# A change to a kernel

A Trainium2 kernel in Tile for eight cores. Each change is traced through the code before it is run; then its result is given, and at the end why.

## The inputs

From the reference program:

~~~python
D_MODEL = 1024
BATCH = 1
SEQ = 256
DEPTH = 2
HEAD_DIM = 128
N_Q_HEADS = 8
N_KV_HEADS = 2
Q_PER_KV = N_Q_HEADS // N_KV_HEADS
ATTN_WIDTH = N_Q_HEADS * HEAD_DIM
KV_WIDTH = N_KV_HEADS * HEAD_DIM
WINDOW = 128
BLOCK = 128
ROPE_THETA = 10000.0
D_RNN = D_MODEL
N_RNN_BLOCKS = 8
RNN_BLOCK_W = D_RNN // N_RNN_BLOCKS
CONV_W = 4
LRU_C = 8.0
N_IN = ATTN_WIDTH + 2 * KV_WIDTH + 2 * D_RNN + 2 * D_MODEL
SPLITS = [ATTN_WIDTH,
          ATTN_WIDTH + KV_WIDTH,
          ATTN_WIDTH + 2 * KV_WIDTH,
          ATTN_WIDTH + 2 * KV_WIDTH + D_RNN,
          ATTN_WIDTH + 2 * KV_WIDTH + 2 * D_RNN,
          ATTN_WIDTH + 2 * KV_WIDTH + 2 * D_RNN + D_MODEL]
N_GROUPS = 4
EXPERTS_PER_GROUP = 8
N_EXPERTS = N_GROUPS * EXPERTS_PER_GROUP
TOP_K = 2
D_EXPERT = 512
MOE_BLOCK = 128
ALPHA = (2 * DEPTH) ** 0.25
BETA = (8 * DEPTH) ** -0.25
LN_EPS = 1e-5
kernel_name = "hybrid_gqa_rglru_hmoe_encoder"
~~~

The reference program's inputs, by name, type and shape, before any split over the cores:

~~~text
x: bfloat16 [1, 256, 1024]
w_in: bfloat16 [2, 1024, 5632]
w_sink: bfloat16 [2, 8]
w_conv: bfloat16 [2, 4, 1024]
b_conv: bfloat16 [2, 1024]
w_rec_gate: bfloat16 [2, 2, 8, 128, 128]
b_rec_gate: bfloat16 [2, 2, 1024]
w_in_gate: bfloat16 [2, 2, 8, 128, 128]
b_in_gate: bfloat16 [2, 2, 1024]
lru_lambda: bfloat16 [2, 2, 1024]
w_attn_o: bfloat16 [2, 1024, 1024]
w_rnn_o: bfloat16 [2, 1024, 1024]
w_out: bfloat16 [2, 1024, 1024]
ln_g: bfloat16 [2, 2, 1024]
ln_b: bfloat16 [2, 2, 1024]
w_router_group: bfloat16 [2, 1024, 4]
b_router_group: bfloat16 [2, 4]
w_router_expert: bfloat16 [2, 1024, 32]
b_router_expert: bfloat16 [2, 32]
w_exp_gate: bfloat16 [2, 32, 1024, 512]
w_exp_up: bfloat16 [2, 32, 1024, 512]
w_exp_down: bfloat16 [2, 32, 512, 1024]
~~~

## The kernel

This version passes the check below.

~~~python
import ml_dtypes
import numpy as np
from concourse import mybir
import concourse.bass as bass
EX = ("core_a", "core_b", "hbm")
ALPHA = float(4 ** 0.25)
EPS = 1e-5
CAP = 64
def input_shard_spec():
    return {
        "w_sink": (None, EX),
        "w_conv": (None, None, EX),
        "b_conv": (None, EX),
        "w_rec_gate": (None, None, EX, None, None),
        "b_rec_gate": (None, None, EX),
        "w_in_gate": (None, None, EX, None, None),
        "b_in_gate": (None, None, EX),
        "lru_lambda": (None, None, EX),
        "w_attn_o": (None, None, EX),
        "w_rnn_o": (None, None, EX),
        "w_out": (None, EX, None),
        "w_exp_gate": (None, EX, None, None),
        "w_exp_up": (None, EX, None, None),
        "w_exp_down": (None, EX, None, None),
    }
def _tables():
    p = np.arange(128)
    inv = 10000.0 ** (-np.arange(0, 128, 2, dtype=np.float64) / 128)
    ang = np.arange(256)[None, :] * inv[:, None]
    eye = np.eye(128)
    tri = (p[:, None] < p[None, :]).astype(np.float64)
    sel = np.zeros((128, 128))
    sel[:4] = np.repeat(np.eye(4), 32, 1)
    dm = np.tile(np.eye(32), (4, 4)) / 1024
    f = np.concatenate([np.cos(ang), np.sin(ang)], 1)
    h = np.concatenate([eye, tri, sel, dm, np.roll(eye, 64, 1)], 1)
    return f.astype(np.float32), h.astype(ml_dtypes.bfloat16)
def kernel(tc, ins, outs):
    nc = tc.nc
    bf, f32, i32 = mybir.dt.bfloat16, mybir.dt.float32, mybir.dt.int32
    AF, OP, AX = mybir.ActivationFunctionType, mybir.AluOpType, mybir.AxisListType
    G = [list(range(8))]
    ftab, htab = _tables()
    ftab_d = nc.inline_tensor(ftab, name="ftab")
    htab_d = nc.inline_tensor(htab, name="htab")
    V, S, P, T = nc.vector, nc.scalar, nc.gpsimd, nc.tensor
    with tc.sbuf_pool(name="const", bufs=1) as cp, tc.sbuf_pool(name="ew", bufs=1) as ew, \
            tc.sbuf_pool(name="work", bufs=1) as wk, tc.sbuf_pool(name="xch", bufs=1) as xp, \
            tc.psum_pool(name="ps", bufs=8) as pp:
        def psum(shape=(128, 512), dt=f32):
            return pp.tile(list(shape), dt, name="ps", tag="ps", bufs=7)
        pid = nc.sync.partition_id()
        ET = mybir.EngineType
        ms = tc.manual_schedule(engines={ET.PE, ET.Activation, ET.DVE, ET.SP})
        ms.__enter__()
        kvg = pid // 4
        hist = []
        DEP = mybir.DependencyInfo(mybir.DependencyClass.Sync, mybir.DependencyReason.DATA)
        pend = []
        state = {"defer": False, "gate": None, "depth": 2.4}
        def wload(out, in_, cost=0.8):
            if state["defer"]:
                pend.append((out, in_, cost))
                return
            d = nc.sync.dma_start(out=out, in_=in_)
            if state["gate"] is not None:
                tc.add_manual_dep(d.ins, state["gate"].ins.name, DEP, reason="load window")
                state["gate"] = None
            acc = 0.0
            for c_, p_ in reversed(hist):
                if acc >= state["depth"]:
                    tc.add_manual_dep(d.ins, p_.ins.name, DEP, reason="bounded queue")
                    break
                acc += c_
            hist.append((cost, d))
        def pump(n, gate=None):
            state["gate"] = gate
            for _ in range(min(n, len(pend))):
                wload(*pend.pop(0))
            state["gate"] = None
        xin = wk.tile([128, 2, 1024], bf, name="xin", tag="w4", bufs=2)
        ht = cp.tile([128, 640], bf, name="ht")
        maskb = cp.tile([128, 2, 256], bf, name="maskb")
        rows = cp.tile([22, 128], bf, name="rows")
        lnr = [wk.tile([4, 4, 256], bf, name=f"lnr{i}", tag="w2", bufs=9) for i in range(2)]
        ft = cp.tile([128, 512], f32, name="ft")
        xown = wk.tile([128, 256], bf, name="xown")
        skb = cp.tile([128, 2], bf, name="skb")
        xv = ins["x"][0].rearrange("(b p) d -> p b d", p=128)
        nc.scalar.dma_start(out=ht[:, 0:128], in_=htab_d[:, 0:128])
        nc.scalar.dma_start(out=xin[:, 0], in_=xv[:, 0])
        nc.scalar.dma_start(out=xin[:, 1], in_=xv[:, 1])
        for r0, r1, nm in ((0, 8, "w_conv"), (8, 10, "b_conv"), (10, 14, "b_rec_gate"), (14, 18, "b_in_gate"), (18, 22, "lru_lambda")):
            src = ins[nm][:]
            nc.scalar.dma_start(out=rows[r0:r1, :], in_=src if nm == "b_conv" else src.rearrange("l t p -> (l t) p"))
        nc.gpsimd.dma_start(out=skb[:], in_=ins["w_sink"][:].rearrange("l o -> o l").broadcast_to([128, 2]))
        ident, tri, swp = ht[:, 0:128], ht[:, 128:256], ht[:, 512:640]
        cosT, sinT = ft[:, 0:256], ft[:, 256:512]
        wrb = [wk.tile([128, 8, 36], bf, name="wrb0", tag="w2", bufs=9), cp.tile([128, 8, 36], bf, name="wrb1")]
        brb = cp.tile([1, 2, 36], bf, name="brb")
        JOFF = {"xr": 1536, "q": 0, "yr": 2560, "ga": 3584, "gr": 4608}
        wz, wgt, wao, wro, wout = {}, {}, {}, {}, {}
        def load_mix(l):
            wv = ins["w_in"][l].rearrange("(k p) f -> p k f", p=128)
            def lz(n):
                t = wk.tile([128, 8, 128], bf, name=f"wz_{n}", tag=f"wz_{n}")
                if n in ("k", "v"):
                    off = kvg * 128 + (1024 if n == "k" else 1280)
                else:
                    off = pid * 128 + JOFF[n]
                wload(t[:], wv[:, :, bass.ds(off, 128)], 1.46)
                wz[l, n] = t
            def lo(nm, dct):
                t = wk.tile([128, 8, 128], bf, name=nm, tag=nm)
                wload(t[:], ins[nm][l].rearrange("(p k) f -> p k f", p=128))
                dct[l] = t
            lz("q")
            lz("k")
            if l == 0:
                wload(ft[0:64, :], ftab_d[:, :], 0.38)
                wload(ht[:, 128:640], htab_d[:, 128:640], 0.38)
            lz("xr")
            lz("v")
            g = wk.tile([128, 4, 128], bf, name="wgt", tag="wgt")
            wload(g[:, 0:2, :], ins["w_rec_gate"][l, :, 0].rearrange("t c d -> c t d"), 0.36)
            wload(g[:, 2:4, :], ins["w_in_gate"][l, :, 0].rearrange("t c d -> c t d"), 0.36)
            wgt[l] = g
            lz("yr")
            lo("w_attn_o", wao)
            lz("ga")
            lz("gr")
            if l == 1:
                load_router(1)
            lo("w_rnn_o", wro)
            t = wk.tile([128, 1024], bf, name="wout", tag="wout")
            wload(t[:], ins["w_out"][l])
            wout[l] = t
        wg, wu, wd = {}, {}, {}
        def load_exp(l):
            for e in range(4):
                for nm, dct in (("w_exp_gate", wg), ("w_exp_up", wu)):
                    t = ew.tile([128, 8, 512], bf, name="ewt", tag="ewt", bufs=12)
                    src = ins[nm][l, e].rearrange("(k p) f -> p k f", p=128)
                    for q in range(4):
                        wload(t[:, q * 2:q * 2 + 2, :], src[:, q * 2:q * 2 + 2, :])
                    dct[l, e] = t
                t = ew.tile([128, 4, 1024], bf, name="ewt", tag="ewt", bufs=12)
                src = ins["w_exp_down"][l, e].rearrange("(k p) f -> p k f", p=128)
                for q in range(4):
                    wload(t[:, q, :], src[:, q, :])
                wd[l, e] = t
        def load_router(l):
            wload(wrb[l][:, :, 0:4], ins["w_router_group"][l].rearrange("(c p) f -> p c f", p=128), 0.45)
            wload(wrb[l][:, :, 4:36], ins["w_router_expert"][l].rearrange("(c p) f -> p c f", p=128), 0.45)
        load_mix(0)
        state["defer"] = True
        load_exp(0)
        state["defer"] = False
        pump(1)
        for nm, i in (("ln_g", 0), ("ln_b", 1)):
            nc.sync.dma_start(out=lnr[i][:], in_=ins[nm][:].rearrange("l i (q c) -> q (l i) c", q=4))
            pump(1)
        xo = ins["x"][0][bass.ds(pid * 32, 32), :].rearrange("t (q c) -> q t c", q=4)
        for q in range(4):
            nc.sync.dma_start(out=xown[q * 32:(q + 1) * 32, :], in_=xo[q])
            pump(1)
        load_router(0)
        nc.sync.dma_start(out=brb[:, :, 0:4], in_=ins["b_router_group"][:].unsqueeze(0))
        pump(1)
        nc.sync.dma_start(out=brb[:, :, 4:36], in_=ins["b_router_expert"][:].unsqueeze(0))
        pump(len(pend))
        onesb = cp.tile([128, 128], bf, name="onesb")
        V.memset(onesb[:], 1.0)
        one1 = cp.tile([1, 32], f32, name="one1")
        P.memset(one1[:], 1.0)
        P.memset(maskb[:], 0.0)
        P.affine_select(out=maskb[:, 0], in_=maskb[:, 0], compare_op=OP.is_ge, fill=-1e30, base=128, pattern=[[-1, 256]], channel_multiplier=1)
        P.affine_select(out=maskb[:, 1], in_=maskb[:, 1], compare_op=OP.is_ge, fill=-1e30, base=0, pattern=[[1, 256]], channel_multiplier=-1)
        iot = cp.tile([128, 256], f32, name="iot")
        P.iota(iot[:], [[1, 256]], base=-1000, channel_multiplier=0, allow_small_or_imprecise_dtypes=True)
        dum = cp.tile([1, 8], f32, name="dum")
        P.memset(dum[:], 1.0)
        wcd = cp.tile([1, 8], f32, name="wcd")
        P.iota(wcd[0:1, 0:4], [[1, 4]], base=12, channel_multiplier=0, allow_small_or_imprecise_dtypes=True)
        P.memset(wcd[0:1, 4:8], 100.0)
        wps = pp.tile([128, 512], f32, name="wps", tag="wps", bufs=1)
        def warm(n):
            for _ in range(n):
                T.matmul(wps[:, 0:128], onesb[:], onesb[:], start=True, stop=True)
        def preload(fn):
            return S.activation(dum[:, 4:5], dum[:, 0:1], fn)
        xT0 = wk.tile([128, 8, 256], bf, name="xT0", tag="w4", bufs=2)
        eyef = cp.tile([128, 128], f32, name="eyef")
        dmf = cp.tile([128, 128], f32, name="dmf")
        epsb = cp.tile([128, 1], f32, name="epsb")
        par = cp.tile([128, 22], f32, name="par")
        bhalf = cp.tile([128, 8], f32, name="bhalf")
        spw = cp.tile([128, 8, 4], f32, name="spw")
        sp4 = cp.tile([128, 2, 4], f32, name="sp4")
        skf = cp.tile([128, 4], f32, name="skf")
        wrf = cp.tile([128, 2, 8, 36], f32, name="wrf")
        brf = cp.tile([1, 2, 36], f32, name="brf")
        lnt = cp.tile([128, 2, 4, 256], bf, name="lnt")
        dg = cp.tile([128, 2, 4, 128], bf, name="dg")
        lam = par[:, 18:22]
        def setup_x():
            warm(28)
            preload(AF.Exp)
            for b in range(2):
                pt = psum((128, 1024), bf)
                ptv = pt[:].rearrange("p (c t) -> p c t", c=8)
                for c in range(8):
                    T.transpose(ptv[:, c, :], xin[:, b, c * 128:(c + 1) * 128], ident)
                V.tensor_copy(xT0[:, 0:4, b * 128:(b + 1) * 128], ptv[:, 0:4, :])
                S.copy(xT0[:, 4:8, b * 128:(b + 1) * 128], ptv[:, 4:8, :])
            P.tensor_copy(eyef[:], ident)
            P.memset(epsb[:], EPS)
        def setup_par():
            pr = psum((128, 1024), bf)
            T.transpose(pr[:, 0:22], rows[:, :], ident[0:22, 0:22])
            V.tensor_copy(par[:], pr[:, 0:22])
            V.tensor_scalar(spw[:, 1], lam, -1.0, None, op0=OP.mult)
            V.tensor_tensor(spw[:, 1], spw[:, 1], lam, op=OP.min)
            S.activation(spw[:, 2], spw[:, 1], AF.Exp)
            V.tensor_scalar_mul(bhalf[:], par[:, 10:18], 0.5)
            for j in range(4):
                S.mul(dg[:, 0, j], ident, par[:, j:j + 1])
        def setup_sp():
            V.tensor_scalar_add(spw[:, 3], spw[:, 2], 2.0)
            V.reciprocal(spw[:, 4], spw[:, 3])
            P.tensor_scalar(spw[:, 0], lam, -1.0, 0.0, op0=OP.mult, op1=OP.max)
            P.tensor_tensor(spw[:, 4], spw[:, 4], spw[:, 2], op=OP.mult)
            P.tensor_tensor(spw[:, 5], spw[:, 4], spw[:, 4], op=OP.mult)
            P.tensor_scalar(spw[:, 6], spw[:, 5], 1.0 / 13, 1.0 / 11, op0=OP.mult, op1=OP.add)
            for cf in (9, 7, 5, 3, 1):
                P.tensor_tensor(spw[:, 6], spw[:, 6], spw[:, 5], op=OP.mult)
                P.tensor_scalar(spw[:, 6], spw[:, 6], 1.0 / cf, None, op0=OP.add)
            P.tensor_tensor(spw[:, 6], spw[:, 6], spw[:, 4], op=OP.mult)
            P.tensor_scalar(spw[:, 6], spw[:, 6], 2.0, None, op0=OP.mult)
            P.tensor_tensor(spw[:, 6], spw[:, 6], spw[:, 0], op=OP.add)
            P.tensor_scalar(sp4[:, 0], spw[:, 6], 4.0, None, op0=OP.mult)
            P.tensor_scalar(sp4[:, 1], spw[:, 6], -4.0, None, op0=OP.mult)
            P.tensor_copy(skf[:, 0:2], skb[:])
            P.tensor_scalar(skf[:, 2:4], skb[:], -1.0, None, op0=OP.mult)
        def setup_pool():
            P.tensor_copy(dmf[:], ht[:, 384:512])
            for j in range(4):
                P.tensor_scalar(dg[:, 1, j], ident, par[:, 4 + j:5 + j], None, op0=OP.mult)
        def setup_late():
            S.copy(wrf[:, 0], wrb[0][:])
            S.copy(brf[:], brb[:])
        xres = xown
        B = {}
        for n in ("ao", "ro", "mx", "y"):
            B[0, n] = B[1, n] = xp.tile([128, 8, 256], bf, name=f"x_{n}")
        B[0, "x1"] = B[1, "x1"] = xp.tile([128, 8, 256], bf, name="x_x1")
        B[0, "g"] = B[1, "g"] = xp.tile([128, 2, 4], f32, name="x_g")
        B[0, "x2"] = xp.tile([128, 8, 256], bf, name="x_x2")
        xTv = lambda k: xT0[:, k, :]
        B[1, "x2"] = B[1, "x1"]
        with tc.collective(replica_groups=G, shared_outs=[t[:] for t in {id(t): t for t in B.values()}.values()], sems=14) as cc:
            sems = iter(cc.sems)
            def xchg(dst, src, **kw):
                s = next(sems)
                inc = cc.remote_dma_broadcast_einops(dst, src, remote_sem=s, **kw)
                cc.wait_inc(s, inc, acquire=[dst])
            zlast = [None]
            def zmm(l, n):
                ps = psum()
                for k in range(8):
                    zlast[0] = T.matmul(ps[:, 0:256], wz[l, n][:, k, :], xTv(k), start=k == 0, stop=k == 7)
                return ps[:, 0:256]
            def layernorm(l, i, sump, xr_, name):
                pre = wk.tile([128, 256], f32, name="ln_pre", tag="ln_pre")
                sq = wk.tile([128, 256], bf, name="ln_sq", tag="ln_sq")
                st = wk.tile([128, 8], f32, name="ln_st", tag="ln_st")
                V.scalar_tensor_tensor(pre[:], xr_[:], ALPHA, sump, op0=OP.mult, op1=OP.add, accum_out=st[:, 0:1])
                S.activation(sq[:], pre[:], AF.Square, accum_out=st[:, 1:2])
                ps = psum()
                warm(16 if i == 0 else 8)
                T.matmul(ps[:, 0:2], dmf[:], st[:, 0:2], start=True, stop=True)
                warm(26 if i == 0 else 10)
                V.tensor_copy(st[:, 2:4], ps[:, 0:2])
                V.scalar_tensor_tensor(st[:, 4:5], st[:, 2:3], st[:, 2:3], st[:, 3:4], op0=OP.mult, op1=OP.subtract)
                S.activation(st[:, 5:6], st[:, 4:5], AF.Sqrt, scale=-1.0, bias=epsb[:])
                li = l * 2 + i
                V.scalar_tensor_tensor(pre[:], pre[:], st[:, 2:3], lnt[:, 0, li, :], op0=OP.subtract, op1=OP.mult)
                V.reciprocal(st[:, 6:7], st[:, 5:6])
                y = wk.tile([128, 256], f32, name=name, tag=name)
                yb = wk.tile([128, 256], bf, name=name + "b", tag=name + "b")
                if i == 0:
                    V.scalar_tensor_tensor(y[:], pre[:], st[:, 6:7], lnt[:, 1, li, :], op0=OP.mult, op1=OP.add)
                    w_x1 = S.copy(yb[:], y[:])
                    if l == 1:
                        pump(3, w_x1)
                else:
                    V.scalar_tensor_tensor(yb[:], pre[:], st[:, 6:7], lnt[:, 1, li, :], op0=OP.mult, op1=OP.add)
                    if l == 0:
                        V.scalar_tensor_tensor(y[:], pre[:], st[:, 6:7], lnt[:, 1, li, :], op0=OP.mult, op1=OP.add)
                return y, yb
            def colsplit(buf, lhs, rhs, n, scale):
                for s2_ in range(4):
                    pm = psum()
                    for c in range(2):
                        for i in range(n):
                            for q in range(4):
                                T.matmul(pm[q * 32:(q + 1) * 32, c * 256:(c + 1) * 256], lhs(i, s2_ * 2 + c), rhs(i, q), start=i == 0, stop=i == n - 1,
                                         tile_position=(0, q * 32))
                    dst = buf[:, s2_ * 2:s2_ * 2 + 2, :]
                    src = pm[:].rearrange("p (c f) -> p c f", c=2)
                    if s2_ % 2 == 0:
                        V.tensor_scalar_mul(dst, src, scale)
                    else:
                        last = S.mul(dst, src, scale)
                return last
            def sum8(buf):
                ps = psum()
                for r in range(8):
                    T.matmul(ps[:, 0:256], ident, buf[:, r, :], start=r == 0, stop=r == 7)
                return ps[:, 0:256]
            for l in range(2):
                if l == 0:
                    setup_x()
                isq = float(128 ** -0.5)
                qk = wk.tile([128, 2, 256], bf, name="qk", tag="qk")
                rp = wk.tile([128, 2, 2, 256], bf, name="rp", tag="w2", bufs=9)
                def rope_mul(i, zz):
                    V.tensor_tensor(rp[:, i, 0], zz, cosT, op=OP.mult)
                    V.tensor_tensor(rp[:, i, 1], zz, sinT, op=OP.mult)
                prq = psum()
                def rope_add(i):
                    T.matmul(prq[:, i * 256:(i + 1) * 256], ident, rp[:, i, 0], start=True, stop=False)
                    T.matmul(prq[:, i * 256:(i + 1) * 256], swp, rp[:, i, 1], start=False, stop=True)
                zq = zmm(l, "q")
                if l == 0:
                    setup_par()
                    V.tensor_copy(ft[64:128, 0:256], ft[0:64, 0:256])
                    V.tensor_scalar(ft[64:128, 256:512], ft[0:64, 256:512], -1.0, None, op0=OP.mult)
                rope_mul(0, zq)
                zk = zmm(l, "k")
                rope_add(0)
                rope_mul(1, zk)
                S.copy(qk[:, 0], prq[:, 0:256])
                pss = psum()
                xrs = wk.tile([128, 260], bf, name="xrs", tag="xrs")
                P.memset(xrs[:, 0:2], 0.0)
                P.memset(xrs[:, 258:260], 0.0)
                def scores():
                    for b in range(2):
                        T.matmul(pss[:, b * 256:(b + 1) * 256], ident, maskb[:, b, :], start=True, stop=False)
                        T.matmul(pss[:, b * 256:(b + 1) * 256], qk[:, 0, b * 128:(b + 1) * 128], qk[:, 1, :], start=False, stop=True)
                if l == 0:
                    rope_add(1)
                    S.copy(qk[:, 1], prq[:, 256:512])
                    scores()
                    zx = zmm(l, "xr")
                else:
                    zx = zmm(l, "xr")
                    rope_add(1)
                    S.copy(qk[:, 1], prq[:, 256:512])
                    scores()
                S.copy(xrs[:, 2:258], zx)
                if l == 0:
                    setup_sp()
                pcv = psum()
                for j in range(4):
                    T.matmul(pcv[:, 0:256], dg[:, l, j], xrs[:, j:j + 256], start=j == 0, stop=j == 3)
                zv = zmm(l, "v")
                sm = wk.tile([128, 8, 2], f32, name="sm", tag="sm")
                V.tensor_reduce(sm[:, 0, :], pss[:].rearrange("p (b k) -> p b k", b=2), axis=AX.X, op=OP.max)
                V.tensor_scalar(sm[:, 1, :], sm[:, 0, :], -isq, skf[:, 2 + l:3 + l], op0=OP.mult, op1=OP.min)
                xc = wk.tile([128, 256], bf, name="xc", tag="xc")
                vT = wk.tile([128, 256], bf, name="vT", tag="vT")
                S.activation(xc[:], pcv[:, 0:256], AF.Identity, bias=par[:, 8 + l:9 + l])
                pe_ = wk.tile([128, 2, 256], f32, name="pe", tag="w2", bufs=9)
                V.tensor_copy(vT[:], zv)
                for b in range(2):
                    S.activation(pe_[:, b], pss[:, b * 256:(b + 1) * 256], AF.Exp, bias=sm[:, 1, b:b + 1], scale=isq, accum_out=sm[:, 2, b:b + 1])
                S.activation(sm[:, 3, :], sm[:, 1, :], AF.Exp, bias=skf[:, l:l + 1])
                tr = wk.tile([128, 4, 256], f32, name="tr", tag="w4", bufs=2)
                pgs_ = [psum(), psum()]
                for g in range(4):
                    T.matmul(pgs_[g // 2][:, (g % 2) * 256:(g % 2) * 256 + 256], wgt[l][:, g, :], xc[:], start=True, stop=True)
                pv = psum((128, 1024), bf)
                for b in range(2):
                    T.transpose(pv[:, b * 128:(b + 1) * 128], vT[:, b * 128:(b + 1) * 128], ident)
                vs = wk.tile([128, 2, 128], bf, name="vs", tag="vs")
                V.tensor_copy(vs[:], pv[:, 0:256].rearrange("p (b d) -> p b d", b=2))
                def gate(g):
                    ci = (0 if g < 2 else 4) + l * 2 + g % 2
                    S.activation(tr[:, g], pgs_[g // 2][:, (g % 2) * 256:(g % 2) * 256 + 256], AF.Tanh, bias=bhalf[:, ci:ci + 1], scale=0.5)
                aa = wk.tile([128, 2, 256], f32, name="aa", tag="w2", bufs=9)
                tl = wk.tile([128, 2, 256], f32, name="tl", tag="w2", bufs=9)
                a2 = tr[:, 0:2]
                uu = tr[:, 2:4]
                hh = wk.tile([128, 2, 256], f32, name="hh", tag="w2", bufs=9)
                def decay(d):
                    sc = l * 2 + d
                    S.activation(aa[:, d], tr[:, d], AF.Exp, bias=sp4[:, 1, sc:sc + 1], scale=sp4[:, 1, sc:sc + 1])
                    S.activation(tl[:, d], tr[:, d], AF.Tanh, bias=sp4[:, 0, sc:sc + 1], scale=sp4[:, 0, sc:sc + 1])
                gate(0)
                V.tensor_tensor(sm[:, 4, :], sm[:, 2, :], sm[:, 3, :], op=OP.add)
                V.reciprocal(sm[:, 5, :], sm[:, 4, :])
                pb = wk.tile([128, 2, 256], bf, name="pb", tag="pb")
                for b in range(2):
                    V.tensor_scalar(pb[:, b], pe_[:, b], sm[:, 5, b:b + 1], None, op0=OP.mult)
                zy = zmm(l, "yr")
                ptt = psum((128, 1024), bf)
                for kb in range(2):
                    for b in range(2):
                        T.transpose(ptt[:, kb * 256 + b * 128:kb * 256 + (b + 1) * 128], pb[:, b, kb * 128:(kb + 1) * 128], ident)
                pT = wk.tile([128, 2, 256], bf, name="pT", tag="pT")
                gate(1)
                decay(0)
                V.tensor_tensor(a2[:, 0], aa[:, 0], aa[:, 0], op=OP.mult)
                for kb in range(2):
                    V.tensor_copy(pT[:, kb], ptt[:, kb * 256:(kb + 1) * 256])
                V.scalar_tensor_tensor(tl[:, 0], a2[:, 0], 1.0, tl[:, 0], op0=OP.add, op1=OP.mult)
                po = psum()
                for kb in range(2):
                    T.matmul(po[:, 0:256], vs[:, kb, :], pT[:, kb, :], start=kb == 0, stop=kb == 1)
                ao = wk.tile([128, 256], bf, name="ao", tag="ao")
                w_ao = V.tensor_copy(ao[:], po[:, 0:256])
                if l == 1:
                    pump(4, w_ao)
                xchg(B[l, "ao"][:], ao[:], repeat="R (l k) d -> S (R l) k d", sizes={"k": 8})
                decay(1)
                gate(2)
                gate(3)
                V.tensor_tensor(a2[:, 1], aa[:, 1], aa[:, 1], op=OP.mult)
                V.scalar_tensor_tensor(tl[:, 1], a2[:, 1], 1.0, tl[:, 1], op0=OP.add, op1=OP.mult)
                for d in range(2):
                    S.activation(tl[:, d], tl[:, d], AF.Sqrt)
                yr = wk.tile([128, 256], f32, name="yr", tag="yr")
                y2 = wk.tile([128, 256], f32, name="y2", tag="y2")
                tg = wk.tile([128, 2, 256], f32, name="tg", tag="w2", bufs=9)
                V.tensor_copy(yr[:], zy)
                P.tensor_tensor(y2[:], yr[:], yr[:], op=OP.mult)
                P.tensor_scalar(y2[:], y2[:], 0.044715, 1.0, op0=OP.mult, op1=OP.add)
                P.tensor_tensor(y2[:], y2[:], yr[:], op=OP.mult)
                S.activation(y2[:], y2[:], AF.Tanh, scale=float(np.sqrt(2 / np.pi)))
                for d in range(2):
                    V.scalar_tensor_tensor(uu[:, d], tr[:, 2 + d], 1.0, xc[:], op0=OP.add, op1=OP.mult)
                V.scalar_tensor_tensor(uu[:, 0], uu[:, 0], 0.5, tl[:, 0], op0=OP.mult, op1=OP.mult)
                V.tensor_tensor_scan(hh[:, 0, :], aa[:, 0, :], uu[:, 0, :], 0.0, op0=OP.mult, op1=OP.add)
                V.scalar_tensor_tensor(uu[:, 1], uu[:, 1], 0.5, tl[:, 1], op0=OP.mult, op1=OP.mult)
                V.tensor_tensor_scan(hh[:, 1, ::-1], aa[:, 1, ::-1], uu[:, 1, ::-1], 0.0, op0=OP.mult, op1=OP.add)
                V.scalar_tensor_tensor(yr[:], y2[:], 1.0, yr[:], op0=OP.add, op1=OP.mult)
                V.tensor_tensor(hh[:, 0], hh[:, 0], hh[:, 1], op=OP.add)
                ro = wk.tile([128, 256], bf, name="ro", tag="ro")
                w_ro = V.scalar_tensor_tensor(ro[:], hh[:, 0], 0.5, yr[:], op0=OP.mult, op1=OP.mult)
                if l == 1:
                    pump(6, w_ro)
                xchg(B[l, "ro"][:], ro[:], repeat="R (l k) d -> S (R l) k d", sizes={"k": 8})
                zgs = [zmm(l, "ga"), zmm(l, "gr")]
                for i in range(2):
                    S.activation(tg[:, i], zgs[i], AF.Tanh, scale=0.5)
                mg = y2
                mgb = wk.tile([128, 256], bf, name="mgb", tag="mgb")
                py = [psum(), psum()]
                def proj(i):
                    w, n = ((wao, "ao"), (wro, "ro"))[i]
                    for k in range(8):
                        T.matmul(py[i][:, 0:256], w[l][:, k, :], B[l, n][:, k, :], start=k == 0, stop=k == 7)
                if l == 0:
                    setup_pool()
                proj(0)
                V.scalar_tensor_tensor(mg[:], tg[:, 0], 1.0, py[0][:, 0:256], op0=OP.add, op1=OP.mult)
                warm(42)
                proj(1)
                V.scalar_tensor_tensor(tg[:, 1], tg[:, 1], 1.0, py[1][:, 0:256], op0=OP.add, op1=OP.mult)
                V.tensor_tensor(mgb[:], mg[:], tg[:, 1], op=OP.add)
                warm(14)
                pmx = wk.tile([128, 8, 256], bf, name="pmx", tag="w4", bufs=2)
                w_mx = colsplit(pmx, lambda i, r: mgb[:, r * 32:(r + 1) * 32], lambda i, q: wout[l][:, q * 256:(q + 1) * 256], 1, 0.5)
                xchg(B[l, "mx"][:], pmx[:], rearrange="R p S f -> S p R f")
                preload(AF.Sqrt)
                if l == 0:
                    setup_late()
                    for g in range(2):
                        for hf in range(2):
                            pln = psum()
                            T.matmul(pln[:], ht[0:4, 256:384], lnr[g][:, hf * 2:hf * 2 + 2, :].rearrange("p a c -> p (a c)"), start=True, stop=True)
                            S.copy(lnt[:, g, hf * 2:hf * 2 + 2, :], pln[:].rearrange("p (a c) -> p a c", a=2))
                else:
                    S.copy(wrf[:, 1], wrb[1][:])
                warm(40 if l else 30)
                if l == 1:
                    pump(6, w_mx)
                x1, x1b = layernorm(l, 0, sum8(B[l, "mx"]), xres, "x1")
                if l == 0:
                    state["defer"] = True
                    load_mix(1)
                    state["defer"] = False
                    pump(6)
                preload(AF.Exp)
                xchg(B[l, "x1"][:], x1b[:], repeat="R (k l) d -> S (R l) k d", sizes={"k": 8})
                px1 = psum()
                for c in range(2):
                    T.transpose(px1[:, c * 128:(c + 1) * 128], x1[:, c * 128:(c + 1) * 128], eyef[:])
                x1T = wk.tile([128, 2, 128], f32, name="x1T", tag="x1T")
                V.tensor_copy(x1T[:], px1[:, 0:256].rearrange("p (c t) -> p c t", c=2))
                pl = psum()
                for c in range(8):
                    T.matmul(pl[0:32, 0:36], x1T[:, c % 2, (c // 2) * 32:(c // 2 + 1) * 32], wrf[:, l, c, :], start=c == 0, stop=False)
                T.matmul(pl[0:32, 0:36], one1[:], brf[:, l, :], start=False, stop=True)
                lg = wk.tile([32, 36], f32, name="lg", tag="lg")
                rt = wk.tile([32, 16], f32, name="rt", tag="rt")
                ge = wk.tile([32, 8], f32, name="ge", tag="ge")
                em = wk.tile([32, 32], f32, name="em", tag="em")
                pe2 = wk.tile([32, 32], f32, name="pe2", tag="pe2")
                V.tensor_copy(lg[:], pl[0:32, 0:36])
                V.tensor_reduce(rt[:, 0:1], lg[:, 0:4], axis=AX.X, op=OP.max)
                V.tensor_scalar_mul(rt[:, 1:2], rt[:, 0:1], -1.0)
                S.activation(ge[:, 0:4], lg[:, 0:4], AF.Exp, bias=rt[:, 1:2], accum_out=rt[:, 2:3])
                V.tensor_scalar(ge[:, 4:8], lg[:, 0:4], rt[:, 0:1], -1e30, op0=OP.is_lt, op1=OP.mult)
                V.tensor_tensor(em[:].rearrange("p (g e) -> p g e", g=4), lg[:, 4:36].rearrange("p (g e) -> p g e", g=4),
                                ge[:, 4:8].unsqueeze(2).broadcast_to([32, 4, 8]), op=OP.add)
                V.max(rt[:, 8:16], em[:])
                V.tensor_scalar_mul(rt[:, 3:4], rt[:, 8:9], -1.0)
                S.activation(pe2[:], em[:], AF.Exp, bias=rt[:, 3:4])
                V.scalar_tensor_tensor(em[:], em[:], rt[:, 9:10], pe2[:], op0=OP.is_ge, op1=OP.mult, accum_out=rt[:, 4:5])
                V.tensor_tensor(rt[:, 5:6], rt[:, 4:5], rt[:, 2:3], op=OP.mult)
                V.reciprocal(rt[:, 6:7], rt[:, 5:6])
                gt = wk.tile([32, 32], f32, name="gt", tag="gt")
                w_g = V.tensor_scalar(gt[:], em[:], rt[:, 6:7], 0.5, op0=OP.mult, op1=OP.mult)
                if l == 1:
                    pump(len(pend), w_g)
                xchg(B[l, "g"][:], gt[:], rearrange="R (h l) (S e) -> S (R l) h e", sizes={"h": 2})
                warm(52 if l else 64)
                Gm = B[l, "g"]
                mk = wk.tile([128, 2, 4], bf, name="mk", tag="mk")
                V.tensor_scalar(mk[:], Gm[:], 0.0, None, op0=OP.is_gt)
                pk = psum()
                T.matmul(pk[:, 0:4], tri, mk[:, 0, :], start=True, stop=True)
                T.matmul(pk[:, 4:8], onesb[:], mk[:, 0, :], start=True, stop=False)
                T.matmul(pk[:, 4:8], tri, mk[:, 1, :], start=False, stop=True)
                T.matmul(pk[:, 8:12], onesb[:], mk[:, 0, :], start=True, stop=False)
                T.matmul(pk[:, 8:12], onesb[:], mk[:, 1, :], start=False, stop=True)
                rk = wk.tile([128, 2, 4], f32, name="rk", tag="rk")
                V.scalar_tensor_tensor(rk[:].rearrange("p h e -> p (h e)"), mk[:].rearrange("p h e -> p (h e)"), -1000.0, pk[:, 0:8], op0=OP.mult, op1=OP.add)
                cnt = wk.tile([128, 8], i32, name="cnt", tag="cnt")
                sel = wk.tile([128, 2, 4, CAP], bf, name="sel", tag="sel")
                slg = wk.tile([128, 2, 4, CAP], bf, name="slg", tag="slg")
                for h in range(2):
                    V.tensor_tensor(sel[:, h], iot[:, 0:CAP].unsqueeze(1).broadcast_to([128, 4, CAP]),
                                    rk[:, h, :].unsqueeze(2).broadcast_to([128, 4, CAP]), op=OP.is_equal)
                    P.tensor_tensor(slg[:, h], sel[:, h], Gm[:, h, :].unsqueeze(2).broadcast_to([128, 4, CAP]), op=OP.mult)
                cd = wk.tile([1, 16], f32, name="cd", tag="cd")
                xe = wk.tile([128, 8, 4 * CAP], bf, name="xe", tag="w4", bufs=2)
                for pr_ in range(2):
                    for c4 in range(2):
                        px = psum()
                        for c in range(4):
                            k = c4 * 4 + c
                            for h in range(2):
                                T.matmul(px[:, c * 128:(c + 1) * 128], B[l, "x1"][:, k // 2 * 2 + h, k % 2 * 128:(k % 2 + 1) * 128],
                                         sel[:, h, pr_ * 2:pr_ * 2 + 2].rearrange("p e s -> p (e s)"), start=h == 0, stop=h == 1)
                        (S.copy if c4 else V.tensor_copy)(xe[:, c4 * 4:c4 * 4 + 4, pr_ * 128:(pr_ + 1) * 128], px[:].rearrange("p (c s) -> p c s", c=4))
                    if pr_ == 0:
                        V.scalar_tensor_tensor(cd[0:1, 0:4], pk[0:1, 8:12], float(CAP), wcd[0:1, 0:4], op0=OP.is_gt, op1=OP.mult, accum_out=cd[0:1, 8:9])
                        V.scalar_tensor_tensor(cd[0:1, 4:8], pk[0:1, 8:12], 128.0, wcd[0:1, 4:8], op0=OP.is_gt, op1=OP.mult, accum_out=cd[0:1, 9:10])
                        V.tensor_copy(cnt[:, 0:4], pk[:, 8:12])
                        V.tensor_tensor(cd[0:1, 10:11], cd[0:1, 8:9], cd[0:1, 9:10], op=OP.add)
                        V.tensor_scalar(cd[0:1, 11:12], cd[0:1, 10:11], 20.0, -1000.0, op0=OP.is_gt, op1=OP.mult)
                        V.scalar_tensor_tensor(cd[0:1, 11:12], cd[0:1, 10:11], -10.0, cd[0:1, 11:12], op0=OP.add, op1=OP.add)
                        V.scalar_tensor_tensor(cnt[0:1, 4:5], cd[0:1, 10:11], 1.0, cd[0:1, 11:12], op0=OP.min, op1=OP.max)
                ov = wk.tile([128, 4], f32, name="ov", tag="ov")
                V.tensor_scalar(ov[:], pk[:, 8:12], float(CAP), None, op0=OP.is_gt)
                sgT = wk.tile([128, 2, 8, 2, 16], bf, name="sgT", tag="sgT")
                def gates_T():
                    pst = psum((128, 1024), bf)
                    for pr_ in range(2):
                        for h in range(2):
                            T.transpose(pst[:, (pr_ * 2 + h) * 128:(pr_ * 2 + h + 1) * 128],
                                        slg[:, h, pr_ * 2:pr_ * 2 + 2, :].rearrange("p e s -> p (e s)"), ident)
                    for pr_ in range(2):
                        V.tensor_copy(sgT[:, pr_].rearrange("p r h l -> p h r l"),
                                      pst[:, pr_ * 256:(pr_ + 1) * 256].rearrange("p (h r l) -> p h r l", h=2, r=8))
                part = wk.tile([128, 8, 256], bf, name="part", tag="w4", bufs=2)
                def experts(e):
                    hid = wk.tile([128, 4, 128], bf, name="hid", tag="hid", bufs=4)
                    th = wk.tile([128, 4, 128], f32, name="th", tag="w2", bufs=9)
                    pgs = []
                    for w in (wg, wu):
                        pg_ = psum()
                        pgv = pg_[:, 0:4 * CAP].rearrange("p (j s) -> p j s", j=4)
                        for j in range(4):
                            for k in range(8):
                                T.matmul(pgv[:, j, :], w[l, e][:, k, j * 128:(j + 1) * 128], xe[:, k, e * CAP:(e + 1) * CAP], start=k == 0, stop=k == 7)
                        pgs.append(pgv)
                    S.activation(th[:, :, 0:CAP], pgs[0], AF.Tanh, scale=0.5)
                    V.scalar_tensor_tensor(th[:, :, 0:CAP], th[:, :, 0:CAP], 1.0, pgs[0], op0=OP.add, op1=OP.mult)
                    V.tensor_tensor(hid[:, :, 0:CAP], th[:, :, 0:CAP], pgs[1], op=OP.mult)
                    return hid
                def down_mm(pr_):
                    pds = [psum(), psum()]
                    for j in range(4):
                        for hf in range(2):
                            for i in range(2):
                                T.matmul(pds[hf][i * 64:(i + 1) * 64, :], hids[pr_ * 2 + i][:, j, 0:CAP], wd[l, pr_ * 2 + i][:, j, hf * 512:(hf + 1) * 512],
                                         start=j == 0, stop=j == 3)
                    return pds
                def down_ev(pr_, pds):
                    if pr_ == 0:
                        yh = [wk.tile([128, 2, 256], bf, name=n_, tag=n_) for n_ in ("pb", "pT")]
                    else:
                        yt = wk.tile([128, 4, 256], bf, name="yt", tag="w2", bufs=9)
                        yh = [yt[:, 0:2], yt[:, 2:4]]
                    for hf in range(2):
                        (V.tensor_copy if hf == 0 else S.copy)(yh[hf][:, :, :] if pr_ == 0 else yh[hf], pds[hf][:].rearrange("p (q f) -> p q f", q=2))
                    return yh
                def xsel(rks, gts, base, E=V):
                    s2 = wk.tile([128, 2, 64], bf, name="s2", tag="s2")
                    g2 = wk.tile([128, 2, 128], bf, name="g2", tag="g2")
                    for h in range(2):
                        V.tensor_scalar(s2[:, h, :], iot[:, base:base + 64], rks[h], None, op0=OP.is_equal)
                    for h in range(2):
                        E.tensor_scalar(g2[:, h, :].rearrange("p (d s) -> p d s", d=2), s2[:, h, :].unsqueeze(1).broadcast_to([128, 2, 64]), gts[h], None, op0=OP.mult)
                    return s2, g2
                def xgather(s2, bk, tx):
                    x2 = wk.tile([128, 8, 64], bf, name="x2e", tag=tx)
                    for c4 in range(2):
                        px_ = bk[:, c4 * 256:(c4 + 1) * 256]
                        for c in range(4):
                            k = c4 * 4 + c
                            for h in range(2):
                                T.matmul(px_[:, c * 64:(c + 1) * 64], B[l, "x1"][:, k // 2 * 2 + h, k % 2 * 128:(k % 2 + 1) * 128], s2[:, h, :],
                                         start=h == 0, stop=h == 1)
                        S.copy(x2[:, c4 * 4:c4 * 4 + 4, :], px_.rearrange("p (c s) -> p c s", c=4))
                    return x2
                def xgate(g2, bk, tg_):
                    gT = wk.tile([128, 8, 2, 16], bf, name="gT", tag=tg_)
                    pt_ = bk.bitcast(bf)
                    for h in range(2):
                        T.transpose(pt_[:, h * 128:(h + 1) * 128], g2[:, h, :], ident)
                    S.copy(gT[:].rearrange("p r h l -> p h r l"), pt_[:, 0:256].rearrange("p (h r l) -> p h r l", h=2, r=8))
                    return gT
                class Extra:
                    def __init__(self, e, prep, b0, b1):
                        self.e, self.b0, self.b1 = e, b0, b1
                        self.x2, self.gT = prep
                    def gate_up(self):
                        pgu = []
                        for wi, w in enumerate((wg, wu)):
                            pg_ = self.b0[:, wi * 256:(wi + 1) * 256]
                            for k in range(8):
                                for i in range(2):
                                    T.matmul(pg_[i * 64:(i + 1) * 64, :], self.x2[:, k, :], w[l, self.e][:, k, i * 256:(i + 1) * 256], start=k == 0, stop=k == 7,
                                             tile_position=(0, i * 64))
                            pgu.append(pg_)
                        th = wk.tile([128, 512], f32, name="th", tag="w2", bufs=9)
                        self.hf = wk.tile([128, 256], bf, name="hidx", tag="w2", bufs=9)
                        S.activation(th[:, 0:256], pgu[0], AF.Tanh, scale=0.5)
                        V.scalar_tensor_tensor(th[:, 0:256], th[:, 0:256], 1.0, pgu[0], op0=OP.add, op1=OP.mult)
                        V.tensor_tensor(self.hf[:], th[:, 0:256], pgu[1], op=OP.mult)
                    def turn(self):
                        pt2 = self.b0.bitcast(bf)
                        for j in range(2):
                            T.transpose(pt2[:, j * 128:(j + 1) * 128], self.hf[:, j * 128:(j + 1) * 128], ident)
                        self.hT = wk.tile([128, 4, 64], bf, name="hTx", tag="w2", bufs=9)
                        V.tensor_copy(self.hT[:].rearrange("p (i j) s -> p j i s", i=2), pt2[:, 0:256].rearrange("p (j i s) -> p j i s", j=2, i=2))
                    def down(self):
                        self.y = wk.tile([128, 512], bf, name="y_", tag="w2", bufs=9)
                        for j in range(4):
                            for i in range(2):
                                T.matmul(self.b1[i * 64:(i + 1) * 64, :], self.hT[:, j, :], wd[l, self.e][:, j, i * 512:(i + 1) * 512], start=j == 0, stop=j == 3,
                                         tile_position=(0, i * 64))
                        V.tensor_copy(self.y[:, 0:256], self.b1[:, 0:256])
                        S.copy(self.y[:, 256:512], self.b1[:, 256:512])
                    def back(self, out, r, q, start, stop=True):
                        r0, c0 = q // 2 * 64, q % 2 * 256
                        T.matmul(out, self.gT[r0:r0 + 64, r].rearrange("p h l -> p (h l)"), self.y[r0:r0 + 64, c0:c0 + 256],
                                 start=start, stop=stop, tile_position=(r0, q * 32))
                hids, ys, pms = [], [], []
                def comb(i, stop):
                    for r in range(8):
                        for q in range(4):
                            T.matmul(pms[r // 2][q * 32:(q + 1) * 32, r % 2 * 256:(r % 2 + 1) * 256], sgT[:, i, r].rearrange("p h l -> p (h l)"),
                                     ys[i][q // 2][:, q % 2], start=i == 0 and r % 2 == 0, stop=stop, tile_position=(0, q * 32))
                def moe(extra):
                    x_ = Extra(extra, (x2p, gTp), xb[:], pds1[0][:]) if extra is not None else None
                    ys[1:] = [down_ev(1, pds1)]
                    if x_:
                        x_.gate_up()
                        comb2(0, False)
                        comb2(1, False)
                        x_.turn()
                        comb2(2, False)
                        x_.down()
                        comb2(3, False)
                    for s2_ in range(4):
                        pm = pms[s2_]
                        if not x_:
                            comb2(s2_, True)
                        else:
                            for c in range(2):
                                for q in range(4):
                                    x_.back(pm[q * 32:(q + 1) * 32, c * 256:(c + 1) * 256], s2_ * 2 + c, q, False, c == 1)
                        (S.copy if s2_ % 2 else V.tensor_copy)(part[:, s2_ * 2:s2_ * 2 + 2, :], pm[:].rearrange("p (c f) -> p c f", c=2))
                def comb2(s2_, last):
                    for c in range(2):
                        r = s2_ * 2 + c
                        for q in range(4):
                            T.matmul(pms[s2_][q * 32:(q + 1) * 32, c * 256:(c + 1) * 256], sgT[:, 1, r].rearrange("p h l -> p (h l)"),
                                     ys[1][q // 2][:, q % 2], start=False, stop=last and c == 1, tile_position=(0, q * 32))
                def overflow(e, base):
                    s2_, g2_ = xsel([rk[:, h, e:e + 1] for h in range(2)], [Gm[:, h, e:e + 1] for h in range(2)], base)
                    prep = xgather(s2_, xb[:], "yr"), xgate(g2_, xb[:], "xc")
                    x_ = Extra(e, prep, xb[:], pds1[0][:])
                    x_.gate_up()
                    x_.turn()
                    x_.down()
                    for s2_ in range(4):
                        for c in range(2):
                            for q in range(4):
                                x_.back(pms[s2_][q * 32:(q + 1) * 32, c * 256:(c + 1) * 256], s2_ * 2 + c, q, True)
                        dst = part[:, s2_ * 2:s2_ * 2 + 2, :]
                        V.tensor_tensor(dst, dst, pms[s2_][:].rearrange("p (c f) -> p c f", c=2), op=OP.add)
                eng3 = (ET.PE, ET.Activation, ET.DVE)
                for e in range(3):
                    hids.append(experts(e))
                    if e == 0:
                        gates_T()
                        rx = wk.tile([128, 2, 6], f32, name="rx", tag="rx")
                        for h in range(2):
                            V.scalar_tensor_tensor(rx[:, h, 0:4], rk[:, h, :], 1.0, ov[:], op0=OP.mult, op1=OP.mult, accum_out=rx[:, h, 4:5])
                            V.scalar_tensor_tensor(rx[:, h, 0:4], Gm[:, h, :], 1.0, ov[:], op0=OP.mult, op1=OP.mult, accum_out=rx[:, h, 5:6])
                        s2p, g2p = xsel([rx[:, h, 4:5] for h in range(2)], [rx[:, h, 5:6] for h in range(2)], 64, P)
                    if e == 1:
                        xb = psum()
                        code = nc.values_load(cnt[0:1, 4:5], engines=eng3, min_val=0, max_val=5)
                        x2p = xgather(s2p, xb[:], "y2")
                gTp = xgate(g2p, xb[:], "gT")
                pds0 = down_mm(0)
                ys.append(down_ev(0, pds0))
                if l == 0:
                    pms[:] = [psum() for _ in range(4)]
                    comb(0, False)
                hids.append(experts(3))
                if l == 1:
                    pms[:] = [psum() for _ in range(4)]
                    comb(0, False)
                pds1 = down_mm(1)
                for _ in range(4):
                    T.matmul(wps[:], onesb[:], ht[:, 0:512], start=True, stop=True)
                for arm in tc.Switch({g: code for g in eng3}, 6):
                    moe(arm - 2 if arm >= 2 else None)
                    if arm == 1:
                        for e in range(4):
                            ce = nc.values_load(cnt[0:1, e:e + 1], engines=eng3, min_val=0, max_val=256)
                            with tc.If({g: ce for g in eng3} if False else ce > CAP):
                                overflow(e, 64)
                                with tc.If(ce > 128):
                                    overflow(e, 128)
                                    overflow(e, 192)
                if l == 0:
                    state["defer"] = True
                    load_exp(1)
                    state["defer"] = False
                xchg(B[l, "y"][:], part[:], rearrange="R p S f -> S p R f")
                if l == 0:
                    pump(6, P.tensor_copy(dum[:, 5:6], part[0:1, 7, 0:1]))
                preload(AF.Sqrt)
                x2, x2b = layernorm(l, 1, sum8(B[l, "y"]), x1, "xn")
                xres = x2
                if l == 0:
                    px2 = psum((128, 1024), bf)
                    for c in range(2):
                        T.transpose(px2[:, c * 128:(c + 1) * 128], x2b[:, c * 128:(c + 1) * 128], ident)
                    x2T = wk.tile([128, 256], bf, name="x2T", tag="x2T")
                    w_x2 = V.tensor_copy(x2T[:], px2[:, 0:256])
                    pump(13, w_x2)
                    xchg(B[0, "x2"][:], x2T[:], repeat="R p f -> S p R f")
                    preload(AF.Exp)
                    warm(27)
                    x2v = B[0, "x2"][:].rearrange("p r (c q t) -> p r c q t", c=2, q=4)
                    xTv = lambda k: x2v[:, :, k % 2, k // 2, :]
                else:
                    xchg(B[1, "x2"][:], x2b[:], repeat="R (k l) d -> S (R l) k d", sizes={"k": 8})
                    ov = outs[0][0].rearrange("(r h l) (q d) -> h r l q d", h=2, l=16, q=4)
                    sv = B[1, "x2"][:].rearrange("p (q h) d -> p q h d", h=2)
                    for h in range(2):
                        (nc.sync if h else nc.scalar).dma_start(out=ov[h], in_=sv[:, :, h, :])
            ms.__exit__(None, None, None)
~~~

## The check

Each version is built for the chip and then run in the instruction-level simulator with its race detector on. The run must end, and the outputs must be finite and agree with the reference within bounds. A version can fail by a data race, a semaphore race, a deadlock, NaN or inf, wrong values, a read of memory that it has not written, or a refusal by the build. The simulator fills memory that was never written with NaN and refuses most reads of bytes that still belong to an earlier tile. Tile gives a tile its slot at its first write; tiles of one tag take their slots in the order in which the code first writes them, while other ready work may be reordered; a deadlock over slots is found when the kernel is built.

## Change 1, to the kernel above

~~~diff
--- before.py
+++ after.py
@@ -425,16 +425,16 @@
                     pump(4, w_ao)
                 xchg(B[l, "ao"][:], ao[:], repeat="R (l k) d -> S (R l) k d", sizes={"k": 8})
                 decay(1)
+                S.activation(a2[:, 1], aa[:, 1], AF.Square)
                 gate(2)
                 gate(3)
-                V.tensor_tensor(a2[:, 1], aa[:, 1], aa[:, 1], op=OP.mult)
                 V.scalar_tensor_tensor(tl[:, 1], a2[:, 1], 1.0, tl[:, 1], op0=OP.add, op1=OP.mult)
                 for d in range(2):
-                    S.activation(tl[:, d], tl[:, d], AF.Sqrt)
+                    P.tensor_scalar(tl[:, d], tl[:, d], 0.0, 0.5, op0=OP.max, op1=OP.pow)
                 yr = wk.tile([128, 256], f32, name="yr", tag="yr")
                 y2 = wk.tile([128, 256], f32, name="y2", tag="y2")
                 tg = wk.tile([128, 2, 256], f32, name="tg", tag="w2", bufs=9)
-                V.tensor_copy(yr[:], zy)
+                S.copy(yr[:], zy)
                 P.tensor_tensor(y2[:], yr[:], yr[:], op=OP.mult)
                 P.tensor_scalar(y2[:], y2[:], 0.044715, 1.0, op0=OP.mult, op1=OP.add)
                 P.tensor_tensor(y2[:], y2[:], yr[:], op=OP.mult)
~~~

### Trace

1. What the hunk alters, in order:
 - `S.activation(a2[:, 1], aa[:, 1], AF.Square)` is inserted after `decay(1)`, and the VectorE `tensor_tensor` that wrote `a2[:, 1]` goes. Buffers: `tr` (tag w4), `aa` (tag w2).
 - The two `S.activation(tl[:, d], ..., AF.Sqrt)` become `P.tensor_scalar(..., 0.0, 0.5, op0=OP.max, op1=OP.pow)`, in place on `tl` (tag w2, f32 SBUF).
 - `V.tensor_copy(yr[:], zy)` becomes `S.copy(yr[:], zy)`; it reads a PSUM tile and writes `yr` (tag yr).
 - No semaphore, tag, shape or index changes.

2. Square hunk. `a2 = tr[:, 0:2]`, so `a2[:, 1]` is `tr[:, 1]`. Does the new write land before `decay(1)` has finished with `tr[:, 1]`? `decay(1)` reads it twice, for the Exp into `aa[:, 1]` and the Tanh into `tl[:, 1]`, both ScalarE and both earlier in code. Square follows on the same strict FIFO queue, and its read of `aa[:, 1]` after the Exp is a tracked RAW dependency for which Tile emits the wait. `gate(2)` and `gate(3)` write `tr[:, 2]` and `tr[:, 3]`, which are disjoint. `gate(1)`, the writer of `tr[:, 1]`, precedes `decay(0)`. This place closes on `sc = l * 2 + d` with d=1: both reads come before the Square in code, so its write after them is a tracked dependency too, for which Tile emits the wait.

3. The reader of that value is `V.scalar_tensor_tensor(tl[:, 1], a2[:, 1], 1.0, tl[:, 1], ...)`. It formerly followed a VectorE write; now it takes a cross-engine wait on ScalarE. Values are a squared either way. `AF.Square` is already used in `layernorm`, so the function exists. `aa[:, 1]` is only read, and the scan still reads it afterwards.

4. Pow hunk, legality. GpSimd cannot touch PSUM; `tl` comes from `wk`, SBUF, f32, [128,256] per d. The form with two immediates and two ops is used on Pool in `setup_sp`: `op0=OP.mult, op1=OP.max`. `OP.pow` on Pool appears nowhere else in the kernel, and the Trainium skill does not say whether it is accepted. That stays an unsettled risk rather than a finding.

5. Pow hunk, numbers. `tl = (a^2 + 1) * tanh(4·sp·(1+t))`. This equals 1−a² for a = exp(−4·sp·(1+t)), with sp positive, so the base is non-negative. Could rounding give a negative base and a NaN? `OP.max` with 0.0 runs first; base 0 to the 0.5 gives 0, finite. So the result is the square root Sqrt gave. The consumer is `uu[:, d] * 0.5 * tl[:, d]`, unchanged.

6. Ordering of the Pool writes. For d=0, `tl[:, 0]` was written by the VectorE stt before `pT`/`po`; for d=1 by the stt just above. Each Pool op has a RAW on VectorE, and the later `V.scalar_tensor_tensor(uu[:, d], ..., tl[:, d])` a RAW on Pool. In-place per partition: each Q7 core serves its own 16 partitions, so no cross-core read occurs.

7. Copy hunk. `zy` comes from `psum()`, so ScalarE may read it; `yr` is f32 SBUF. Writer of `zy`: `zmm(l, "yr")`, eight matmuls on PE, complete before the copy by Tile's dependency. Does holding `zy` longer starve the seven slots? First writes run pcv, zv, pgs0, pgs1, pv, zy, ptt, po, zga, zgr, py0, py1. Only six tiles follow `zy` before the first `pm` of `colsplit`, and the copy comes long before that in code, so holding it likely starves none of them.

8. Is there a cycle of engines? PE, ScalarE, VectorE and SP keep code order. ScalarE: decay(1), Square, gate 2, gate 3, copy yr, Tanh y2. The copy needs PE's `zy`, issued before `po`. Pool's `y2` chain needs `yr` from ScalarE; the pows need VectorE's two stt. ScalarE's Tanh needs Pool's `y2`. VectorE's `uu` stt needs Pool's pow. VectorE's stt for tl[:,1] needs Square, which needs only earlier ScalarE work. Whichever order Pool takes for the pows and the y2 chain, neither input waits on the other's output, so all edges point backwards.

9. Slots. `yr` is first written by ScalarE; at l=1 its slot's earlier users are layer 0's `yr` and, in `overflow`, the `x2e` tile; both end with layer 0. `hh` is still written before `tg` in code, so the w2 order is as printed. `V.scalar_tensor_tensor(yr[:], y2[:], ...)` overwrites `yr` only after `y2`, which depends on Pool's last read of `yr`.

10. Weighing: no race, slot cycle, unwritten read or value change follows from the printed lines. The riskiest new access is Pool's in-place pow on `tl`, ordered by the stt before and the `uu` stt after; `OP.max` with 0.0 keeps it finite. The remaining doubt is builder acceptance of pow on Pool. Forecast: the version passes.

Verdict before the run: it passes the check (chance of passing: 80 in 100).

### Result

The version was refused by the build.

~~~text
AssertionError: tensor_scalar on nc.gpsimd: op0=max and op1=pow must each be one of bypass, add, subtract, mult, max, min, is_equal, is_gt, is_ge, is_le, is_lt, the Pool engine's TENSOR_SCALAR op set (neuron-cc: NCC_IXCG966 "Instruction engine check failed (Pool)"; a bit-vector op pair is a Vector-engine-only form there, NCC_IBIR766). not_equal and the bit-vector ops run on nc.vector.tensor_scalar; divide, pow, mod and abs_max on neither engine's tensor_scalar
~~~

## Trying a fix

The message refuses `tensor_scalar` on `nc.gpsimd` with op0=max and op1=pow. Of the two, `max` is in the printed Pool set and `pow` is not; the message adds that pow runs on neither engine's `tensor_scalar`. The change's line `P.tensor_scalar(tl[:, d], tl[:, d], 0.0, 0.5, op0=OP.max, op1=OP.pow)` sets it off, the only use of `OP.pow` in the kernel. Step 4 of the trace left its acceptance open. A repair has to supply the square root by an accepted instruction. Moving the line to `V.tensor_scalar` would meet the same bar, so the ScalarE `AF.Sqrt` returns for this one line. The ScalarE Square and the ScalarE copy of `zy` stay. The other printed Pool `tensor_scalar` calls use only mult, max and add.

~~~diff
--- before.py
+++ after.py
@@ -431,5 +431,5 @@
                 V.scalar_tensor_tensor(tl[:, 1], a2[:, 1], 1.0, tl[:, 1], op0=OP.add, op1=OP.mult)
                 for d in range(2):
-                    P.tensor_scalar(tl[:, d], tl[:, d], 0.0, 0.5, op0=OP.max, op1=OP.pow)
+                    S.activation(tl[:, d], tl[:, d], AF.Sqrt)
                 yr = wk.tile([128, 256], f32, name="yr", tag="yr")
                 y2 = wk.tile([128, 256], f32, name="y2", tag="y2")
~~~

No `pow` remains, so this refusal cannot recur. ScalarE now runs Square, gates 2 and 3, both Sqrts, then the copy of `zy`. The second Sqrt waits for VectorE's product in `tl[:, 1]`, which needs only the earlier Square and Tanh; no wait points forward. No tile or slot is added, and `zy` keeps its PSUM slot until the copy, well before `colsplit`. A second fault hidden behind the refusal is the small remaining risk. Chance of passing: 93 in 100.

The patched version passed the check.

The run confirms that `AF.Sqrt` on ScalarE removes the refusal, and that Square and the `zy` copy pass with it; the patched version was not run on a chip. The patch cures the fault for the check. It gives up the square root's move to Pool and the clamp `OP.max` with 0.0. The code shows no other `OP.pow` to mend. Neither kept move was tested alone.

## Why change 1 failed

The deciding rule is the builder's: each op of a GpSimd `tensor_scalar` must be in that engine's own set, whatever the operands. It comes from the message. Before the change `S.activation(tl[:, d], tl[:, d], AF.Sqrt)` kept these lines clear of it, since a ScalarE activation carries a function and no ALU op; the Trainium skill's ScalarE page lists `Sqrt` among the functions.

On a chip. The build refuses this version, so no program exists and nothing reaches a chip.

The trace in hindsight. Step 4 stopped short, and the forecast of step 10 was wrong. Step 4 noted that "`OP.pow` on Pool appears nowhere else in the kernel" and then set this aside as "an unsettled risk rather than a finding". The precedent it quoted, `op0=OP.mult, op1=OP.max`, shows only that the two-op form with immediates is legal for those ops; it says nothing of pow, yet step 10 forecast a pass.

The printed code gave a warning: both square roots of the passing kernel, in `layernorm` and on `tl`, go through `AF.Sqrt` on ScalarE. The engine table of the Trainium skill's overview also gives transcendentals to ScalarE and names sqrt among those VectorE is not for. That was a reason for doubt and no proof; the message prints the exact op set.

Step 6 misplaces one line: the VectorE write of `tl[:, 0]` comes after the two copies into `pT` and before `po`, not before both; the dependency it names is the same. The patched version keeps the ScalarE copy of `zy` and passes, which agrees with step 7's conclusion for that version.

To carry over. When a change moves a function onto GpSimd's `tensor_scalar`, check each ALU op by itself: the set admits add, subtract, mult, max, min, bypass and the listed comparisons, and pow is on neither GpSimd's nor VectorE's `tensor_scalar`.
